# A change to a kernel

A Trainium2 kernel in raw Bass. Each change is traced through the code before it is run; then its result is given, and at the end why.

## The inputs

From the reference program:

~~~python
D_MODEL = 1024
BATCH = 1
SEQ = 2048
DEPTH = 1
DEC_BATCH = 8
DEC_SEQ = 8
PAST_LEN = 16384
PAGE_SIZE = 128
N_MIXERS = 2
SSM_WIDTH = D_MODEL // 2
SSM_GROUP = 16
SSM_GROUPS = SSM_WIDTH // SSM_GROUP
SSM_STATE = 64
SGU_WIDTH = D_MODEL
SGU_HEADS = 8
SGU_HEAD_DIM = SGU_WIDTH // SGU_HEADS
CHUNK = 128
N_EXPERT_GROUPS = 4
EXPERTS_PER_GROUP = 4
N_EXPERTS = N_EXPERT_GROUPS * EXPERTS_PER_GROUP
TOP_K = 2
D_EXPERT = D_MODEL // 4
EPS = 1e-6
kernel_name = "hybrid_s5_sgu_hmoe_step"
_drawn_inputs = setup_inputs
def setup_inputs(seed: int = 0) -> dict:
    key = jax.random.key(seed)
    ks = jax.random.split(key, 32)
    f32 = jnp.float32
    n = jnp.arange(SSM_STATE, dtype=f32)
    return {
        "x_prompt": _normal(ks[0], (BATCH, SEQ, D_MODEL), 1.0),
        "x_sample": _normal(ks[1], (DEC_BATCH, DEC_SEQ, D_MODEL), 1.0),
        "state_ssm_re": _normal(ks[2], (DEC_BATCH, SSM_GROUPS, SSM_STATE), 0.1),
        "state_ssm_im": _normal(ks[3], (DEC_BATCH, SSM_GROUPS, SSM_STATE), 0.1),
        "norm_mix": 1.0 + _normal(ks[4], (DEPTH, D_MODEL), 0.05),
        "norm_ffn": 1.0 + _normal(ks[5], (DEPTH, D_MODEL), 0.05),
        "norm_final": 1.0 + _normal(ks[6], (D_MODEL,), 0.05),
        "ssm_w_in": _normal(ks[7], (D_MODEL, SSM_WIDTH), D_MODEL ** -0.5),
        "ssm_lambda_re": -0.5 + _normal(ks[8], (SSM_GROUPS, SSM_STATE), 0.01),
        "ssm_lambda_im": math.pi * n[None, :] + _normal(ks[9], (SSM_GROUPS, SSM_STATE), 0.01),
        "ssm_log_step": jax.random.uniform(ks[10], (SSM_GROUPS,), f32, math.log(1e-3), math.log(1e-1)),
        "ssm_b_re": _normal(ks[11], (SSM_GROUPS, SSM_STATE, SSM_GROUP), (2 * SSM_GROUP) ** -0.5),
        "ssm_b_im": _normal(ks[12], (SSM_GROUPS, SSM_STATE, SSM_GROUP), (2 * SSM_GROUP) ** -0.5),
        "ssm_c_re": _normal(ks[13], (SSM_GROUPS, SSM_GROUP, SSM_STATE), (2 * SSM_STATE) ** -0.5),
        "ssm_c_im": _normal(ks[14], (SSM_GROUPS, SSM_GROUP, SSM_STATE), (2 * SSM_STATE) ** -0.5),
        "ssm_d": 1.0 + _normal(ks[15], (SSM_GROUPS, SSM_GROUP), 0.1),
        "ssm_w_out": _normal(ks[16], (SSM_WIDTH, 2 * D_MODEL), SSM_WIDTH ** -0.5),
        "sgu_w_in": _normal(ks[17], (D_MODEL, 2 * SGU_WIDTH), D_MODEL ** -0.5),
        "sgu_norm_g": 1.0 + _normal(ks[18], (SGU_WIDTH,), 0.05),
        "sgu_norm_b": _normal(ks[19], (SGU_WIDTH,), 0.02),
        "sgu_w_s": _normal(ks[20], (SGU_HEADS, CHUNK, CHUNK), CHUNK ** -0.5),
        "sgu_b_s": 1.0 + _normal(ks[21], (SGU_HEADS, CHUNK), 0.1),
        "sgu_w_out": _normal(ks[22], (SGU_WIDTH, D_MODEL), SGU_WIDTH ** -0.5),
        "moe_router_group": _normal(ks[23], (DEPTH, D_MODEL, N_EXPERT_GROUPS), D_MODEL ** -0.5),
        "moe_router_expert": _normal(ks[24], (DEPTH, D_MODEL, N_EXPERTS), D_MODEL ** -0.5),
        "moe_w_gate": _normal(ks[25], (DEPTH, N_EXPERTS, D_MODEL, D_EXPERT), D_MODEL ** -0.5),
        "moe_w_up": _normal(ks[26], (DEPTH, N_EXPERTS, D_MODEL, D_EXPERT), D_MODEL ** -0.5),
        "moe_w_down": _normal(ks[27], (DEPTH, N_EXPERTS, D_EXPERT, D_MODEL), D_EXPERT ** -0.5),
    }
def setup_inputs(seed=0):
    import zlib
    import numpy as np
    out = dict(_drawn_inputs(seed))
    spreads = {}
    factors = {}
    for name, (base, spread) in spreads.items():
        noise = np.random.default_rng([zlib.crc32(name.encode()), seed]).standard_normal(out[name].shape)
        drawn = base * np.exp(spread * noise) if base else spread * noise
        out[name] = jnp.asarray(drawn.astype(out[name].dtype))
    for name, factor in factors.items():
        out[name] = (out[name] * factor).astype(out[name].dtype)
    return out
~~~

## The kernel

This version passes the check below. Parts that the changes do not touch are left out, as marked.

~~~python
from contextlib import ExitStack
import concourse.bass as bass
from concourse import mybir
F32 = mybir.dt.float32
I32 = mybir.dt.int32
U32 = mybir.dt.uint32
F32R = mybir.dt.float32r
ALU = mybir.AluOpType
ACT = mybir.ActivationFunctionType
AX = mybir.AxisListType.X
ds = bass.ds
P = 128
D = 1024
SEQ, DECB, DECS = 2048, 8, 8
L = 8
NCH = DECB + SEQ // L
NP_CH = SEQ // L
NT = NCH * L
KD = D // P
W = 512
G, GC, ST = 32, 16, 64
PR = G // 2
CB = W // P
TT = -(-NT // P)
TF = NT // P
LAST = NT - TF * P
# ... lines 27 to 52 left out
TA = 1 + 2 * L
HALF = NP_CH // 2
FILLS = 1 + 2 * (G // 4)
K_AT, TURN_AT = 11, 13
# ... lines 57 to 60 left out
def hybrid_kernel(nc, x_rows, x_first, x_cols, s0, par, bc_in, d_in, gmix, gffn, gfin, w_in, w_out, w_route,
                  w_gu, w_dn, y_out, st_out):
    yD = nc.dram_tensor("y_by_block", (CB, P, 8, NCH), F32, kind="Internal").ap()
# ... lines 64 to 67 left out
    with outer:
        scope = [outer]
        def sb(name, shape, dt=F32):
            return scope[0].enter_context(nc.sbuf_tensor(name, shape, dt))
# ... lines 72 to 75 left out
        pbig = outer.enter_context(nc.psum_tensor("pbig", [P, 8, 512], F32))
# ... lines 77 to 93 left out
        U = sb("U", [P, G, NCH])
        FO = sb("FO", [P, 2, PR, DECB + 1])
        mix = ExitStack()
        scope[0] = mix
        E = sb("E", [P, 2, PR, L * GC])
# ... lines 99 to 111 left out
        F0 = sb("F0", [P, 2, PR, DECB])
# ... lines 113 to 142 left out
        w2 = sb("w2", [P, CB, 2 * D])
        bonly.close()
        mix.close()
        cst = ExitStack()
        scope[0] = cst
        w2H, w2L = [None] * 4, [None] * 4
# ... lines 149 to 155 stand in the diff
        place = sb("place", [P, 2, TT])
        high = sb("high", [P, 2, TT])
        tokf = sb("tokf", [P, TT])
        tokB = sb("tokB", [P, TT])
        desc = sb("desc", [P, 4])
        R1 = [sb(f"R1{i}", [P, TT]) for i in range(2)]
        ytail = sb("ytail", [P, 8, NCH])
        w2L[2] = sb("w2L2", [P, CB, 512], F32R)
        w2H[3] = sb("w2H3", [P, CB, 512], F32R)
        w2L[3] = sb("w2L3", [P, CB, 512], F32R)
        for n in (0, 1):
            w2H[n] = sb(f"w2H{n}", [P, CB, 512], F32R)
# ... lines 168 to 174 stand in the diff
        xnT = sb("xnT", [P, KD, P])
        ssq = sb("ssq", [P, TT])
        nv = sb("nv", [P, 8])
        nvi = sb("nvi", [P, 2], I32)
        R3 = [sb(f"R3{i}", [P, TT, 4]) for i in range(2)]
        R1 += [sb(f"R1{i}", [P, TT]) for i in range(2, 4)]
# ... lines 181 to 185 left out
        sel = sb("sel", [P, TT, 3])
        EX = sb("EX", [P, 2, TT, NE])
        EP = sb("EP", [P, TT, NE])
# ... lines 189 to 218 left out
        WR = sb("WR", [P, EW])
        est.close()
        wst.close()
# ... lines 222 to 230 stand in the diff
        S = {n: sem(n) for n in names}
        block = outer.enter_context(nc.Block())
# ... lines 233 to 251 left out
        def _(sp):
            def x_load(t):
                b, rows = t % 2, a_rows(t)
                if t >= 2:
                    sp.wait_ge(S["xl_done"], t - 1)
                sp.dma_start(xT[b][:, :, 0:rows], x_cols[t][:, :, 0:rows]).then_inc(S[f"x_in{b}"], 16)
            def row_load(t):
# ... lines 259 to 263 left out
                else:
                    h, j = divmod(t - 1, L)
                    k = j * NCH + DECB + h * HALF
                    src = x_rows[k:k + HALF, :]
                sp.dma_start(xrow[b][0:a_rows(t), :], src).then_inc(S[f"xrow_in{b}"], 16)
            sp.dma_start(PAR[:, :, :], par).then_inc(S["par_in"], 16)
            sp.dma_start(gm_sb[:, :], gmix).then_inc(S["gm_in"], 16)
# ... lines 271 to 289 stand in the diff
            for n in range(G // 8):
                sp.wait_ge(S["t_zero"], n + 1)
# ... lines 292 to 295 left out
            sp.wait_ge(S["tr_done"], FILLS)
            sp.dma_start(w2[:, :, :], w_out).then_inc(S["wout_in"], 16)
            sp.wait_ge(S["sq_done"], TA)
            sp.dma_start(gl_b, gfin.partition_broadcast(P)).then_inc(S["gl_in"], 16)
            for cb in range(CB - 1):
                sp.wait_ge(S["gelu_done"], 8 * (cb + 1))
                sp.dma_start(yD[cb], U[:, cb * 8:(cb + 1) * 8, :]).then_inc(S["y_stored"], 16)
                sp.wait_ge(S["y_stored"], 16 * (cb + 1))
                for g in range(8):
# ... lines 305 to 322 stand in the diff
            def c_load(t):
                b, rows = t % 2, rows_of(t)
                if t >= 2:
                    sp.wait_ge(S["x2_done"], t - 1)
                sp.dma_start(cut(xr[b], rows)[:, :], x_rows[t * P:t * P + rows, :]).then_inc(S[f"xr_in{b}"], 16)
            def c_store(t):
                b, rows = t % 2, rows_of(t)
# ... lines 330 to 335 stand in the diff
            sp.dma_start(tabD.rearrange("(p c) w -> p c w", p=P), tab[:, :, :]).then_inc(S["tab_clear"], 16)
            sp.wait_ge(S["w2_lo"], CB)
            sp.wait_ge(S["w2_hi"], CB)
# ... lines 339 to 341 left out
            for t in range(TT):
                c_store(t)
                if t + 2 < TT:
                    c_load(t + 2)
            sp.wait_ge(S["tab_in"], 16 * 2 * TT)
# ... lines 347 to 357 left out
        def _(pool):
# ... lines 359 to 390 left out
            pool.memset(pt[:, 0:1], 0.0).then_inc(S["wt_small"], 1)
            pool.wait_ge(S["wt_small"], 1)
# ... lines 393 to 395 left out
            cmul(F0[:, 0, :, :], F0[:, 1, :, :], s0_sb[:, 0, :, :], s0_sb[:, 1, :, :], pre, pim,
                 pt[:, 0:PR * DECB].rearrange("p (r k) -> p r k", k=DECB), None)
            pool.memset(pt[:, 0:1], 0.0).then_inc(S["f0_ready"], 1)
            pool.wait_ge(S["um_done"], TA)
            pool.wait_ge(S["xl_done"], TA)
            pool.memset(T[:, 0:8, :], 0.0).then_inc(S["t_zero"], 1)
            for b in range(SB):
                pool.memset(Sc[b][:, :, DECB:DECB + 1], 0.0).then_inc(S["sp_zero"], 1)
                pool.memset(Ss[b][:, :, 0:DECB + 1], 0.0).then_inc(S["sp_zero"], 1)
            def b_final(r):
                b = r % SB
                pool.wait_ge(S["turned_on"], 2 * r + 2)
                pool.tensor_tensor(FO[:, 0, r, DECB:DECB + 1], Sc[b][:, 0, NCH:NCH + 1], Ss[b][:, 1, NCH:NCH + 1], ALU.subtract).then_inc(S["fo_done"], 1)
                pool.tensor_tensor(FO[:, 1, r, DECB:DECB + 1], Sc[b][:, 1, NCH:NCH + 1], Ss[b][:, 0, NCH:NCH + 1], ALU.add).then_inc(S["fo_done"], 1)
            for r in range(PR):
# ... lines 411 to 432 stand in the diff
            pool.iota(tokB[:, :], [[P, TT]], base=int(BIG), channel_multiplier=1, allow_small_or_imprecise_dtypes=True).then_inc(S["consts"], 1)
            pool.iota(slotc[:, :], [[0, 1]], base=0, channel_multiplier=1, allow_small_or_imprecise_dtypes=True).then_inc(S["consts"], 1)
            def file_rows(t, batch):
                rows = P if t < TF else LAST
                pool.wait_ge(S["idx_done"], batch + 1)
# ... lines 438 to 460 stand in the diff
            pool.wait_ge(S["rl_evac"], TT)
            pool.wait_ge(S["st_stored"], 16)
            pool.wait_ge(S["dchc"], NC * TT)
            for b in range(2):
                pool.wait_ge(S[f"x2_st{b}"], 32 * (TF // 2 + 1 - b))
# ... lines 466 to 549 left out
        def _(act):
# ... lines 551 to 555 left out
            def x_hi(t):
# ... lines 557 to 560 left out
                act.activation(xH[b][:, :, 0:rows], xT[b][:, :, 0:rows], ACT.Copy).then_inc(S["xh_done"], 1)
            def x_root(t):
                b, rows = t % 2, a_rows(t)
                act.wait_ge(S[f"xrow_in{b}"], 16 * (t // 2) + 16)
                if t >= 1:
                    act.wait_ge(S["sq_done"], t)
                act.activation(xrow[b][0:rows, :], xrow[b][0:rows, :], ACT.Square, accum_out=asq[0:rows, t:t + 1]).then_inc(S["sq_done"], 1)
                act.wait_ge(S["sq_done"], t + 1)
                act.activation(rin[0:rows, t:t + 1], asq[0:rows, t:t + 1], ACT.Sqrt, scale=1.0 / D, bias=epsc[0:rows, :]).then_inc(S["std_done"], 1)
            def w1_hi(k):
                act.wait_ge(S[f"win{k}"], 16)
                act.activation(w1H[:, k, :], w1[:, k, :], ACT.Copy, scale=gm_sb[:, k:k + 1]).then_inc(S["w1_hi"], 1)
            def spread(q):
                act.wait_ge(S["tr_done"], q + 1)
                bank = pbig[:, 4 + q % 4, :]
                if q == 0:
                    act.wait_ge(S["w1_lo"], KD)
                    act.activation(U[:, :, 0:DECB], bank[:, 0:G * DECB].rearrange("p (g k) -> p g k", g=G), ACT.Copy).then_inc(S["ue_act"], 1)
                else:
                    h, f = divmod(q - 1, 8)
                    k = DECB + h * HALF
                    act.activation(U[:, 4 * f:4 * f + 4, k:k + HALF], bank.rearrange("p (g k) -> p g k", g=4), ACT.Copy).then_inc(S["ue_act"], 1)
            def x_scale(t):
# ... lines 584 to 587 left out
                if t == L + 1:
                    act.wait_ge(S["tr_done"], 9)
                act.wait_ge(S["um_done"], t + 1)
                act.activation(us[0:rows, :, L - 1 - j, :], pbig[0:rows, t % 4, :].rearrange("p (g c) -> p g c", c=GC), ACT.Copy,
                               scale=rin[0:rows, t:t + 1]).then_inc(S["us_done"], 1)
            def k_out():
                act.wait_ge(S["k_done"], 1)
                for n in range(G // 8):
                    rows = slice(2 * n * GC, (2 * n + 1) * GC)
                    for h in range(2):
                        act.activation(Kp[rows, :, :].rearrange("c (r h) k -> c r h k", h=2)[:, :, h, :],
# ... lines 599 to 605 stand in the diff
            w1_hi(1)
            act.wait_ge(S["c_g1"], 1)
            act.activation(AN[:, 3, :, :], AN[:, 1, :, :], ACT.Sin).then_inc(S["act_small"], 1)
            act.activation(AN[:, 4, :, :], AN[:, 2, :, :], ACT.Sin).then_inc(S["act_small"], 1)
            for k in range(2, KD):
# ... lines 611 to 623 stand in the diff
                        spread(q)
                if t == L + 3:
                    x_scale(t - 2)
                if t >= 1 and t != L + 2:
                    x_scale(t - 1)
# ... lines 629 to 641 stand in the diff
                    act.activation(U[:, 2 * r + g, :], pbig[:, 4 + 2 * (r % 2) + g, 0:NCH], ACT.Gelu_apprx_tanh).then_inc(S["gelu_done"], 1)
            def w2_hi(n):
# ... lines 644 to 654 stand in the diff
                r = slice(8 * h, 8 * h + 8)
                act.activation(CLn[:, r, :], CL[:, 0, r, GC:(L + 1) * GC], ACT.Copy, scale=-1.0).then_inc(S["cl_neg"], 1)
            act.wait_ge(S["um_done"], TA)
            act.wait_ge(S["xl_done"], TA)
            act.wait_ge(S["tr_done"], FILLS)
            act.wait_ge(S["k_full"], G // 8)
            for r in range(SB):
# ... lines 662 to 668 stand in the diff
                    b_head(r + SB)
            act.wait_ge(S["wout_in"], 16)
# ... lines 671 to 681 stand in the diff
                rows = P if t < TF else LAST
                if t >= 1:
                    act.wait_ge(S["x2_done"], t)
                    act.wait_ge(S["ssq_done"], t)
                for n in range(2):
                    act.wait_ge(S["a_done"], 4 * t + 1 + n)
                    act.activation(sg[0:rows, n * 512:(n + 1) * 512], pbig[0:rows, 2 + n, :], ACT.Sigmoid).then_inc(S["sig_done"], 1)
            def c_square(t):
                b, rows = t % 2, P if t < TF else LAST
                act.wait_ge(S["x2_done"], t + 1)
                act.activation(sg[0:rows, :], x2[b][0:rows, :], ACT.Square, accum_out=ssq[0:rows, t:t + 1]).then_inc(S["ssq_done"], 1)
            def c_turned(t):
                rows = P if t < TF else LAST
                for n in range(2):
                    act.wait_ge(S["xt_done"], 2 * t + n + 1)
                    if n == 0 and t >= 1:
                        act.wait_ge(S["rl_done"], t)
                    act.activation(xnT[:, 4 * n:4 * n + 4, 0:rows],
                                   pbig[:, 4 + n, :].rearrange("p (a m) -> p a m", a=4)[:, :, 0:rows], ACT.Copy).then_inc(S["xt_evac"], 1)
            def c_routed(t):
                rows = P if t < TF else LAST
                act.wait_ge(S["rl_done"], t + 1)
                act.wait_ge(S["dchc"], NC * t + NC)
                act.activation(logit[0:rows, t, :], pbig[0:rows, 6, 0:20], ACT.Copy,
                               scale=rr[0:rows, t:t + 1]).then_inc(S["rl_evac"], 1)
# ... lines 707 to 712 left out
            def cut_hi(to, c):
# ... lines 714 to 717 left out
                else:
                    act.activation(WH[:, ds(to + c * CW, CW)], WR[:, c * CW:(c + 1) * CW], ACT.Copy).then_inc(S["hi_split"], 1)
# ... lines 720 to 741 left out
            def e_x(s, b):
                if not early(s):
                    act.wait_ge(S["gu_done"], s - 1)
                for n in range(2):
                    act.wait_ge(S["xgt_done"], 2 * s + n + 1)
                    act.activation(xgH[b][:, 4 * n:4 * n + 4, :], pbig[:, 4 + n, :].rearrange("p (a m) -> p a m", a=4), ACT.Copy).then_inc(S["xgt_evac"], 1)
# ... lines 748 to 754 left out
            def e_ht_hi(s, b):
# ... lines 756 to 758 left out
                act.activation(hTH[b][:, :, :], pbig[:, 7, 0:2 * P].rearrange("p (a m) -> p a m", a=2), ACT.Copy).then_inc(S["ht_hi"], 1)
# ... lines 760 to 819 left out
        def _(pe):
# ... lines 821 to 832 left out
                    mm = pe.matmul(out, xL[b][:, k, 0:rows], w1H[:, k, :], start=False, stop=(k == KD - 1))
                mm.then_inc(S["um_done"], 1)
# ... lines 835 to 842 stand in the diff
                if q == 0:
                    pe.wait_ge(S["us8_in"], 16 * L)
                    for g in range(G):
                        mm = pe.transpose(bank[:, g * DECB:(g + 1) * DECB], us8[:, g, :, :].rearrange("p j c -> p (j c)"), ident[0:DECB, 0:DECB])
                else:
                    h, f = divmod(q - 1, 8)
                    if f == 0:
                        pe.wait_ge(S["us_done"], 1 + L + h * L)
                    for n in range(4):
                        g = 4 * f + n
                        mm = pe.transpose(bank[:, n * P:(n + 1) * P], us[:, g, :, :].rearrange("p j c -> p (j c)"), ident[:, :])
                mm.then_inc(S["tr_done"], 1)
            def k_groups():
                pe.wait_ge(S["cl_ready"], 1)
                pe.wait_ge(S["ue_act"], 9)
# ... lines 858 to 863 left out
                                               CL[h * ST:(h + 1) * ST, a, r, 0:L * GC], start=(a == 0), stop=(a == 1))
                mm.then_inc(S["k_done"], 1)
# ... lines 866 to 875 stand in the diff
                mm.then_inc(S["et_done"], 1)
# ... lines 877 to 883 stand in the diff
                        a_spread(q)
# ... lines 885 to 904 stand in the diff
                        mm = pe.matmul(pbig[h:h + ST, 2 * b + a, 0:NCH], E[:, a, r, h:h + ST], U[:, 2 * r + g, :], start=True, stop=True)
                mm.then_inc(S["v_done"], 1)
# ... lines 907 to 914 stand in the diff
                    pe.wait_ge(S["cl_neg"], r // 8 + 1)
                pe.wait_ge(S["sp_zero"], 2 * SB)
                pe.wait_ge(S["sp_head"], r + 1)
                if r >= 2:
                    pe.wait_ge(S["gelu_done"], 2 * r - 2)
                q = r % SB
                outs = [pbig[:, 4 + 2 * b + g, 0:NCH] for g in range(2)]
                for g in range(2):
                    pe.matmul(outs[g], T[:, 2 * r + g, :], U[:, 2 * r + g, :], start=True, stop=False)
                def part(table, states, last):
                    for g in range(2):
                        h = slice(g * ST, (g + 1) * ST)
                        mm = pe.matmul(outs[g], table[h, :], states[h, 0:NCH], start=False, stop=last)
                        if last:
                            mm.then_inc(S["y_done"], 1)
                pe.wait_ge(S["turned_on"], 2 * r + 1)
                for a in range(2):
                    part(CL[:, a, r, GC:(L + 1) * GC], Sc[q][:, a, :], False)
# ... lines 933 to 945 stand in the diff
                    if n == 2 or t == 0:
                        pe.wait_ge(S["ys_lo"], 2 * t + 1)
                    if t == 0:
                        pe.wait_ge(S["w2_lo"], (2, 3, 0, 1).index(n) + 1)
                    else:
                        pe.wait_ge(S["sig_done" if n >= 2 else "x2_done"], 2 * t - 3 + n if n >= 2 else t)
                    for k in ks:
                        if k == CB - 1:
                            pe.wait_ge(S["ys_lo"], 2 * t + 2)
                        pe.matmul(pbig[0:rows, n, :], ysH[b][:, k, 0:rows], w2H[n][:, k, :], start=(k == 0), stop=False)
                        pe.matmul(pbig[0:rows, n, :], ysH[b][:, k, 0:rows], w2L[n][:, k, :], start=False, stop=False)
                        mm = pe.matmul(pbig[0:rows, n, :], ysL[b][:, k, 0:rows], w2H[n][:, k, :], start=False, stop=(k == CB - 1))
                    if k == CB - 1:
                        mm.then_inc(S["a_done"], 1)
            def c_turn(t):
                b, rows = t % 2, P if t < TF else LAST
                pe.wait_ge(S["x2_done"], t + 1)
                for n in range(2):
                    if t >= 1:
                        pe.wait_ge(S["xt_evac"], 2 * t - 1 + n)
# ... lines 966 to 968 left out
                    mm.then_inc(S["xt_done"], 1)
            def c_logit(t):
                rows = P if t < TF else LAST
                pe.wait_ge(S["xt_evac"], 2 * t + 2)
                if t >= 1:
                    pe.wait_ge(S["rl_evac"], t)
                for k in range(KD):
                    mm = pe.matmul(pbig[0:rows, 6, 0:20], xnT[:, k, 0:rows], wr_sb[:, k, :], start=(k == 0), stop=(k == KD - 1))
                mm.then_inc(S["rl_done"], 1)
# ... lines 978 to 985 left out
            for t in range(TT):
                if t == 0:
                    c_proj(0, (2, 3, 0, 1), range(CB - 1))
                    c_proj(0, (2, 3, 0, 1), (CB - 1,))
                    pe.wait_ge(S["gelu_done"], G)
# ... lines 991 to 998 left out
                if t == 1:
                    pe.wait_ge(S["wr_scaled"], KD)
# ... lines 1001 to 1008 left out
            pe.matmul(pbig[:, 0, 0:NE], ones[:, :], EP[:, TF, :], start=False, stop=True).then_inc(S["tot_done"], 1)
# ... lines 1010 to 1095 left out
        def _(dve):
# ... lines 1097 to 1119 left out
            def x_lo(t):
                b, rows = t % 2, a_rows(t)
                dve.wait_ge(S["xh_done"], t + 1)
                tt(xL[b][:, :, 0:rows], xT[b][:, :, 0:rows], xH[b][:, :, 0:rows].bitcast(F32), ALU.subtract).then_inc(S["xl_done"], 1)
            def x_factor(t):
                rows = a_rows(t)
                dve.wait_ge(S["std_done"], t + 1)
                dve.reciprocal(rin[0:rows, t:t + 1], rin[0:rows, t:t + 1]).then_inc(S["rin_done"], 1)
            def spread(q):
                dve.wait_ge(S["tr_done"], q + 1)
                h, f = divmod(q - 1, 8)
                k = DECB + h * HALF
                dve.tensor_copy(U[:, 4 * f:4 * f + 4, k:k + HALF], pbig[:, 4 + q % 4, :].rearrange("p (g k) -> p g k", g=4)).then_inc(S["ue_dve"], 1)
# ... lines 1133 to 1200 left out
            def e_table(h, im):
                l, n = slice(4 * h, 4 * h + 4), [P, PR, 4, GC]
                bre, bim = (BB[:, a, :, :].unsqueeze(2).to_broadcast(n) for a in range(2))
                pre, pim = (PW[:, a, l, :].rearrange("p l r -> p r l").unsqueeze(3).to_broadcast(n) for a in range(2))
                out = E[:, im, :, 4 * h * GC:4 * (h + 1) * GC].rearrange("p r (l c) -> p r l c", c=GC)
                ta = p1[:, 0:4 * PR * GC].rearrange("p (r l c) -> p r l c", l=4, c=GC)
                ch.go(tt(ta, bre, pim if im else pre, ALU.mult))
                ch(tt(out, bim, pre if im else pim, ALU.mult))
                last = tt(out, ta, out, ALU.add if im else ALU.subtract)
                if h and im:
                    last.then_inc(S["e_ready"], 1)
                    dve.wait_ge(S["e_ready"], 1)
                else:
                    ch(last)
# ... lines 1215 to 1220 left out
            def turn_table(l, im, h=slice(0, PR)):
# ... lines 1222 to 1228 left out
                last = tt(out, tl, out, ALU.add if im else ALU.subtract)
                if n == NP_CH // 2 and im and h.stop == PR:
                    last.then_inc(S["tabs_ready"], 1)
                    dve.wait_ge(S["tabs_ready"], 1)
                else:
                    ch(last)
            for t in range(TA):
                if 1 <= t < TA - 1:
# ... lines 1237 to 1255 stand in the diff
                    k_diagonal()
# ... lines 1257 to 1271 stand in the diff
                b = r % 2
                v = pbig[:, 2 * b:2 * b + 2, DECB:NCH]
                dve.wait_ge(S["v_done"], r + 1)
                if r >= 1:
# ... lines 1276 to 1282 stand in the diff
                mg = mag8[:, r:r + 1].to_broadcast([P, NP_CH])
                for a in range(2):
                    dve.tensor_tensor_scan(r1[b][:, a, :], mg, z[:, a, :], 0.0, ALU.mult, ALU.add).then_inc(S["scan_done"], 1)
            def b_mix(r):
                b = r % 2
                dve.wait_ge(S["rot_done"], 2 * r + 2)
                if r >= 1:
                    dve.wait_ge(S["scan_done"], 2 * r - 1)
                tt(z[:, 0, :], r1[b][:, 0, :], r2[:, 1, :], ALU.add).then_inc(S["z_done"], 1)
                if r >= 1:
                    dve.wait_ge(S["scan_done"], 2 * r)
                tt(z[:, 1, :], r1[b][:, 1, :], r2[:, 0, :], ALU.subtract).then_inc(S["z_done"], 1)
            def b_turn(r):
                b, q = r % 2, r % SB
                if r >= SB:
                    dve.wait_ge(S["y_done"], 2 * (r - SB) + 2)
                    dve.wait_ge(S["fo_done"], 2 * (r - SB) + 2)
                dve.wait_ge(S["scan_done"], 2 * r + 2)
                tt(Sc[q][:, :, DECB + 1:NCH + 1], r1[b][:, :, :], turns(r)[0], ALU.mult).then_inc(S["turned_on"], 1)
                tt(Ss[q][:, :, DECB + 1:NCH + 1], r1[b][:, :, :], turns(r)[1], ALU.mult).then_inc(S["turned_on"], 1)
            b_rot(0)
            b_mix(0)
            for r in range(PR):
                if r + 1 < PR:
                    if r >= 1:
                        dve.wait_ge(S["turned_on"], 2 * r)
                    b_rot(r + 1)
                b_scan(r)
# ... lines 1311 to 1321 stand in the diff
                tt(w2L[n][:, :, :], w2[:, :, n * 512:(n + 1) * 512], w2H[n][:, :, :].bitcast(F32), ALU.subtract).then_inc(S["w2_lo"], 1)
            dve.wait_ge(S["turned_on"], 2 * PR)
# ... lines 1324 to 1329 stand in the diff
            dve.wait_ge(S["rt_in"], 32)
            dve.wait_ge(S["y_done"], G)
            for k in range(KD):
                ts(wr_sb[:, k, :], wr_sb[:, k, :], gf_p[:, k:k + 1], None, ALU.mult).then_inc(S["wr_scaled"], 1)
            dve.memset(rr[:, :], 0.0).then_inc(S["rr_zero"], 1)
            dve.wait_ge(S["rr_zero"], 1)
            def c_mix(t):
                b, rows = t % 2, P if t < TF else LAST
                at = [0]
                def lk(ins):
                    at[0] += 1
                    ins.then_inc(S["dchc"], 1)
                    dve.wait_ge(S["dchc"], NC * t + at[0])
                dve.wait_ge(S[f"xr_in{b}"], 8 * (t - b) + 16)
                if t >= 2:
                    dve.wait_ge(S[f"x2_st{b}"], 16 * (t - b))
                    dve.wait_ge(S["xt_done"], 2 * t - 2)
                dve.wait_ge(S["sig_done"], 2 * t + 2)
                dve.wait_ge(S["a_done"], 4 * t + 4)
# ... lines 1349 to 1351 left out
                dve.nop().then_inc(S["x2_done"], 1)
                dve.wait_ge(S["ssq_done"], t + 1)
# ... lines 1354 to 1369 left out
            def route_a(n):
# ... lines 1371 to 1373 left out
                dve.wait_ge(S["rl_evac"], hi)
# ... lines 1375 to 1387 left out
                tt(R3[0][:, T_, :], logit[:, T_, 0:NG], peak[0][:, B_, 0:1].to_broadcast([P, m, 4]), ALU.subtract).then_inc(S["exp_in"], 1)
# ... lines 1389 to 1441 left out
            def cut_piece(to, e, k):
                if k < KD:
                    w = ds(to + k * 2 * DE, 2 * DE)
                    dve.wait_ge(S["hi_split"], e * PIECES + (k + 1))
                    stt(WL[:, w], WR[:, k * 2 * DE:(k + 1) * 2 * DE], gf_p[:, k:k + 1], WH[:, w].bitcast(F32),
                        ALU.mult, ALU.subtract).then_inc(S["lo_split"], 1)
                else:
                    w = ds(to + UP_CUTS * CW, CW)
                    dve.wait_ge(S["hi_split"], e * PIECES + PIECES)
                    tt(WL[:, w], WR[:, UP_CUTS * CW:], WH[:, w].bitcast(F32), ALU.subtract).then_inc(S["lo_split"], 1)
# ... lines 1452 to 1455 left out
            for part in range(2):
                c_y_lo(1, part)
            for t in range(TT):
                if t == TF:
                    route_b(2)
                c_mix(t)
                if t + 2 < TT:
                    for part in range(2):
                        c_y_lo(t + 2, part)
                if t in ROUTE_B:
# ... lines 1466 to 1472 stand in the diff
            ne, nti, ntf, cum, mask, begs = tei[:, 0, :], tei[:, 1, :], te[:, 1, :], te[:, 2, :], te[:, 3, :], te[:, 4, :]
            e_, beg, e15, h_, u_, col, at_, nx, f_, g_ = (wv[:, k:k + 1] for k in range(10))
# ... lines 1475 to 1507 left out
            dve.wait_ge(S["st_stored"], 16)
            dve.wait_ge(S["rl_evac"], TT)
            def e_x_lo(s, b):
                for n in range(2):
# ... lines 1512 to 1514 left out
                    tt(xgL[b][:, 4 * n:4 * n + 4, :], pbig[:, 4 + n, :].rearrange("p (a m) -> p a m", a=4),
                       xgH[b][:, 4 * n:4 * n + 4, :].bitcast(F32), ALU.subtract).then_inc(S["xgt_lo"], 1)
# ... lines 1517 to 1521 left out
            def e_ht(s, b):
# ... lines 1523 to 1526 left out
                tt(hTL[b][:, :, :], ht, hTH[b][:, :, :].bitcast(F32), ALU.subtract).then_inc(S["ht_evac"], 1)
# ... lines 1528 to 1605 left out
        rows = np.concatenate([s.reshape(NCH - NP_CH, L, -1), p.reshape(NP_CH, L, -1)], 0)
# ... lines 1607 to 1655 left out
~~~

## The check

Each version is built for the chip and then run in the instruction-level simulator with its race detector on. The run must end, and the outputs must be finite and agree with the reference within bounds. A version can fail by a data race, a semaphore race, a deadlock, NaN or inf, wrong values, a read of memory that it has not written, or a refusal by the build. The simulator fills memory that was never written with NaN and refuses most reads of bytes that still belong to an earlier tile.

## Change 1, to the kernel above

~~~diff
--- before.py
+++ after.py
@@ -149,7 +149,6 @@
         w2H[2] = sb("w2H2", [P, CB, 512], F32R)
         ysH = [sb("ysH0", [P, CB, P], F32R)]
         ysL = [sb("ysL0", [P, CB, P], F32R)]
-        ys = [sb("ys0", [P, CB, P])]
         logit = sb("logit", [P, TT, 20])
         late = sb("late", [P, 2, TT])
         eid = sb("eid", [P, 2, TT])
@@ -168,7 +167,6 @@
             w2L[n] = sb(f"w2L{n}", [P, CB, 512], F32R)
         ysH.append(sb("ysH1", [P, CB, P], F32R))
         ysL.append(sb("ysL1", [P, CB, P], F32R))
-        ys.append(sb("ys1", [P, CB, P]))
         sg = sb("sg", [P, D])
         xr = [U[:, 24:G, :].rearrange("p g k -> p (g k)")[:, b * D:(b + 1) * D] for b in range(2)]
         x2 = [sb(f"x2{b}", [P, D]) for b in range(2)]
@@ -222,9 +220,9 @@
         names = """par_in gm_in bc_in win0 win1 win2 win3 win4 win5 win6 win7 rt_in gl_in dch act_small c_g1 c_pool eps_set ld_done
             x_in0 x_in1 xrow_in0 xrow_in1 w1_hi w1_lo xh_done xl_done sq_done std_done rin_done um_done us_done us8_in tr_done ue_act ue_dve
             kd_ready f0_ready ph_ready pws_ready pool_chain cl_ready e_ready wt_small tabs_ready k_done k_evac k_full et_done et_evac
-            t_zero t_in0 t_in1 t_in2 t_in3 v_done v_used rot_done z_done scan_done turned_on sp_zero sp_head cl_neg fo_done y_done gelu_done
-            y_stored y_in y_tail st_stored
-            wout_in w2_hi w2_lo ys_done ys_hi ys_lo a_done sig_done x2_done xr_in0 xr_in1 x2_st0 x2_st1 wr_scaled rr_zero xt_done xt_evac rl_done rl_evac ssq_done dchc
+            t_zero t_in0 t_in1 t_in2 t_in3 v_done rot_done z_done scan_done turned_on sp_zero sp_head cl_neg fo_done y_done gelu_done
+            y_stored yt_st0 yt_st1 yt_st2 yt_st3 y_in y_tail fo_raw fo_sum st_stored
+            wout_in w2_hi w2_lo ys_hi ys_lo a_done sig_done x2_done xr_in0 xr_in1 x2_st0 x2_st1 wr_scaled rr_zero xt_done xt_evac rl_done rl_evac ssq_done dchc
             dchd exp_d consts tab_set tab_clear d_ready pos_done pos_read idx_done tab_in tab_first tab_ready tot_done words_set words_done ctl_done exp_in rec_set
             gat0 gat1 gat2 gat3 xgt_done xgt_evac xgt_lo gu_done h_done sl_done ht_done ht_evac hi_split lo_split dn_done dn_evac wts0 wts1 wts2
 ag0 ag1 ag2 ag3 as0 as1 as2 as3 os0 os1 os2 os3 acc_sq mean_set root_set fo_done_e ht_hi""".split()
@@ -271,19 +269,21 @@
             x_load(0)
             for k in range(KD):
                 sp.dma_start(w1[:, k, :], w_in[:, k, :]).then_inc(S[f"win{k}"], 16)
+            x_load(1)
             for dst_, src in ((BC[:, :, :, :], bc_in), (s0_sb[:, :, :, :], s0), (d_sb[:, :], d_in)):
                 sp.dma_start(dst_, src).then_inc(S["bc_in"], 16)
+            x_load(2)
             row_load(0)
-            x_load(1)
             row_load(1)
             sp.dma_start(gf_p[:, :], gffn).then_inc(S["rt_in"], 16)
             sp.dma_start(wr_sb[:, :, :], w_route).then_inc(S["rt_in"], 16)
             for t in range(2, TA):
-                x_load(t)
+                if t >= 3:
+                    x_load(t)
                 row_load(t)
-                if t == 2:
+                if t in (4, 5):
                     sp.wait_ge(S["us_done"], 1)
-                    for j in range(L):
+                    for j in range(4 * t - 16, 4 * t - 12):
                         sp.dma_start(us8[:, :, L - 1 - j, :], us[j * DECB:(j + 1) * DECB, :, 0, :]).then_inc(S["us8_in"], 16)
             sp.wait_ge(S["um_done"], TA)
             sp.wait_ge(S["k_full"], G // 8)
@@ -305,18 +305,27 @@
                     sp.dma_start(U[g * GC:(g + 1) * GC, cb * 8:(cb + 1) * 8, :],
                                  yD[cb].rearrange("(i c) g k -> g c i k", c=GC)[g]).then_inc(S["y_in"], 16)
             cb = CB - 1
-            for q in range(4):
+            def tail_store(q):
                 sp.wait_ge(S["gelu_done"], 8 * cb + 2 * q + 2)
-                sp.dma_start(yD[cb][:, 2 * q:2 * q + 2, :], U[:, cb * 8 + 2 * q:cb * 8 + 2 * q + 2, :]).then_inc(S["y_stored"], 16)
-                if q == 0:
-                    sp.wait_ge(S["tabs_ready"], 1)
-                    sp.wait_ge(S["wt_small"], 1)
-                    sp.wait_ge(S["k_done"], 1)
-                sp.wait_ge(S["y_stored"], 16 * (cb + q + 1))
+                sp.dma_start(yD[cb][:, 2 * q:2 * q + 2, :], U[:, cb * 8 + 2 * q:cb * 8 + 2 * q + 2, :]).then_inc(S[f"yt_st{q}"], 16)
+            def tail_load(q):
+                sp.wait_ge(S[f"yt_st{q}"], 16)
                 for g in (2 * q, 2 * q + 1):
                     sp.dma_start(ytail[g * GC:(g + 1) * GC, :, :],
                                  yD[cb].rearrange("(i c) g k -> g c i k", c=GC)[g]).then_inc(S["y_tail"], 16)
+            tail_store(0)
+            tail_store(1)
+            sp.wait_ge(S["tabs_ready"], 1)
+            sp.wait_ge(S["wt_small"], 1)
+            sp.wait_ge(S["k_done"], 1)
+            tail_load(0)
+            tail_store(2)
+            tail_load(1)
+            tail_store(3)
+            tail_load(2)
+            tail_load(3)
             sp.wait_ge(S["fo_done"], 2 * PR)
+            sp.wait_ge(S["fo_sum"], 1)
             sp.dma_start(st_out, FO[:, :, :, :]).then_inc(S["st_stored"], 16)
             def rows_of(t):
                 return P if t < TF else LAST
@@ -330,6 +339,8 @@
                 sp.wait_ge(S["x2_done"], t + 1)
                 for xD in (x2D, sumD):
                     sp.dma_start(xD[t * P:t * P + rows, :], cut(x2[b], rows)[:, :]).then_inc(S[f"x2_st{b}"], 16)
+            for q in range(4):
+                sp.wait_ge(S[f"yt_st{q}"], 16)
             c_load(0)
             c_load(1)
             sp.wait_ge(S["tab_set"], 1)
@@ -411,22 +422,6 @@
                 if r < 3:
                     pool.memset(T[:, 8 * r + 8:8 * r + 16, :], 0.0).then_inc(S["t_zero"], 1)
                 b_final(r)
-            yflat = U[:, :, :].rearrange("p (b i) k -> p b (i k)", b=CB)
-            ylast = ytail[:, :, :].rearrange("p i k -> p (i k)")
-            def c_copy(t, part):
-                b, rows = t % 2, P if t < TF else LAST
-                if part == 0:
-                    if t == 0:
-                        pool.wait_ge(S["y_in"], 16 * (CB - 1) * 8)
-                        pool.wait_ge(S["v_done"], PR)
-                    if t >= 2:
-                        pool.wait_ge(S["ys_lo"], 2 * t - 2)
-                    pool.tensor_copy(ys[b][:, 0:CB - 1, 0:rows], yflat[:, 0:CB - 1, t * P:t * P + rows]).then_inc(S["ys_done"], 1)
-                else:
-                    if t == 0:
-                        pool.wait_ge(S["y_tail"], 16 * 8)
-                    pool.tensor_copy(ys[b][:, CB - 1, 0:rows], ylast[:, t * P:t * P + rows]).then_inc(S["ys_done"], 1)
-            c_copy(0, 0)
             pool.wait_ge(S["y_done"], G)
             pool.iota(desc[:, :], [[-1, 4]], base=4, channel_multiplier=0, allow_small_or_imprecise_dtypes=True).then_inc(S["consts"], 1)
             pool.iota(tokf[:, :], [[P, TT]], base=0, channel_multiplier=1, allow_small_or_imprecise_dtypes=True).then_inc(S["consts"], 1)
@@ -438,23 +433,11 @@
                 for c in range(2):
                     pool.indirect_dma_start(tabD, bass.IndirectOffsetOnAxis(ap=at_rec[0:rows, c, t:t + 1], axis=0),
                                             rec[0:rows, c, t, :], None).then_inc(S["tab_in"], 16)
-            c_copy(0, 1)
-            for part in range(2):
-                c_copy(1, part)
             ch(pool.memset(tab[:, :, :], 0.0))
             pool.iota(tab[:, :, SUM_AT:OUT_AT + 1].bitcast(U32), [[0, COLS], [0, 2]], base=int(BIG), channel_multiplier=0).then_inc(S["tab_set"], 1)
-            for t in range(2, 15):
-                for part in range(2):
-                    c_copy(t, part)
             pool.wait_ge(S["tab_clear"], 16)
-            for t in range(0, 4):
+            for t in range(0, 7):
                 file_rows(t, 0)
-            for part in range(2):
-                c_copy(15, part)
-            for t in range(4, 7):
-                file_rows(t, 0)
-            for part in range(2):
-                c_copy(16, part)
             for n, (lo, hi) in enumerate(BATCHES[1:]):
                 for t in range(lo, hi):
                     file_rows(t, n + 1)
@@ -599,7 +582,7 @@
                                        pbig[rows, 6 + h, :].rearrange("p (g k) -> p g k", g=4), ACT.Copy).then_inc(S["k_evac"], 1)
             def turned(f):
                 act.wait_ge(S["et_done"], f + 1)
-                act.activation(E[:, :, 2 * f:2 * f + 2, :], pbig[:, 6 + f % 2, :].rearrange("p (a r m) -> p a r m", a=2, r=2), ACT.Copy).then_inc(S["et_evac"], 1)
+                act.activation(E[:, :, 2 * f:2 * f + 2, :], pbig[:, 4 + f % 4, :].rearrange("p (a r m) -> p a r m", a=2, r=2), ACT.Copy).then_inc(S["et_evac"], 1)
             act.wait_ge(S["gm_in"], 16)
             x_hi(0)
             w1_hi(0)
@@ -611,13 +594,11 @@
                 w1_hi(k)
             act.wait_ge(S["eps_set"], 1)
             x_hi(1)
-            x_root(0)
-            x_root(1)
             for t in range(TA):
                 if 1 <= t < TA - 1:
                     x_hi(t + 1)
-                    x_root(t + 1)
-                if t == 3:
+                x_root(t)
+                if t == 7:
                     spread(0)
                 if t in (L + 2, L + 3):
                     for q in range(4 * (t - L) - 7, 4 * (t - L) - 3):
@@ -629,13 +610,13 @@
                 if t == K_AT + 1:
                     k_out()
                 if t > TURN_AT:
-                    turned(2 * (t - 1 - TURN_AT))
-                    turned(2 * (t - 1 - TURN_AT) + 1)
+                    for f in range(3 * (t - 1 - TURN_AT), min(3 * (t - TURN_AT), PR // 2)):
+                        turned(f)
             x_scale(TA - 1)
-            turned(PR // 2 - 2)
-            turned(PR // 2 - 1)
-            for q in range(10, FILLS, 2):
+            for q in range(10, FILLS):
                 spread(q)
+            yflat = U[:, :, :].rearrange("p (b i) k -> p b (i k)", b=CB)
+            ylast = ytail[:, :, :].rearrange("p i k -> p (i k)")
             def b_gelu(r):
                 for g in range(2):
                     act.wait_ge(S["y_done"], 2 * r + g + 1)
@@ -644,11 +625,16 @@
                 act.activation(w2H[n][:, :, :], w2[:, :, n * 512:(n + 1) * 512], ACT.Copy).then_inc(S["w2_hi"], 1)
             def c_y_hi(t, part):
                 b, rows = t % 2, P if t < TF else LAST
-                act.wait_ge(S["ys_done"], 2 * t + part + 1)
+                if t == 0 and part == 0:
+                    act.wait_ge(S["y_in"], 16 * (CB - 1) * 8)
+                if t == 0 and part == 1:
+                    act.wait_ge(S["y_tail"], 16 * 8)
                 if t >= 2 and part == 0:
                     act.wait_ge(S["a_done"], 4 * t - 4)
-                k = slice(0, CB - 1) if part == 0 else slice(CB - 1, CB)
-                act.activation(ysH[b][:, k, 0:rows], ys[b][:, k, 0:rows], ACT.Copy).then_inc(S["ys_hi"], 1)
+                if part == 0:
+                    act.activation(ysH[b][:, 0:CB - 1, 0:rows], yflat[:, 0:CB - 1, t * P:t * P + rows], ACT.Copy).then_inc(S["ys_hi"], 1)
+                else:
+                    act.activation(ysH[b][:, CB - 1, 0:rows], ylast[:, t * P:t * P + rows], ACT.Copy).then_inc(S["ys_hi"], 1)
             def b_head(r):
                 act.activation(Sc[r % SB][:, :, 0:DECB], s0_sb[:, :, r, :], ACT.Copy).then_inc(S["sp_head"], 1)
             def cl_turned(h):
@@ -662,7 +648,13 @@
                 b_head(r)
             for h in range(2):
                 cl_turned(h)
+            def fo_raw(r):
+                act.wait_ge(S["v_done"], r + 1)
+                act.activation(FO[:, :, r, 0:DECB], pbig[:, 2 * (r % 2):2 * (r % 2) + 2, 0:DECB], ACT.Copy).then_inc(S["fo_raw"], 1)
+            fo_raw(0)
+            fo_raw(1)
             for r in range(PR - 2):
+                fo_raw(r + 2)
                 b_gelu(r)
                 if r + SB < PR:
                     act.wait_ge(S["y_done"], 2 * r + 2)
@@ -671,11 +663,11 @@
             act.wait_ge(S["v_done"], PR)
             w2_hi(2)
             b_gelu(PR - 2)
+            c_y_hi(0, 0)
             act.wait_ge(S["turned_on"], 2 * PR)
-            w2_hi(3)
-            c_y_hi(0, 0)
             b_gelu(PR - 1)
             act.wait_ge(S["y_done"], G)
+            w2_hi(3)
             w2_hi(0)
             w2_hi(1)
             def c_gate(t):
@@ -835,8 +827,10 @@
             def a_spread(q):
                 if 4 <= q < 9:
                     pe.wait_ge(S["ue_act"], q - 3)
-                elif q >= 13:
-                    pe.wait_ge(S["ue_dve" if q % 2 else "ue_act"], (q - 11) // 2 if q % 2 else 9 + (q - 12) // 2)
+                elif q == 13:
+                    pe.wait_ge(S["ue_dve"], 1)
+                elif q >= 14:
+                    pe.wait_ge(S["ue_act"], q - 4)
                 if q == 9:
                     pe.wait_ge(S["et_evac"], PR // 2)
                 bank = pbig[:, 4 + q % 4, :]
@@ -866,10 +860,12 @@
             def e_spread(f):
                 if f == 0:
                     pe.wait_ge(S["e_ready"], 1)
+                    pe.wait_ge(S["ue_act"], 9)
+                if f == 2:
                     pe.wait_ge(S["k_evac"], G // 4)
-                if f >= 2:
-                    pe.wait_ge(S["et_evac"], f - 1)
-                bank = pbig[:, 6 + f % 2, :]
+                if f >= 4:
+                    pe.wait_ge(S["et_evac"], f - 3)
+                bank = pbig[:, 4 + f % 4, :]
                 for a in range(2):
                     for r in range(2):
                         mm = pe.transpose(bank[:, (2 * a + r) * P:(2 * a + r + 1) * P], E[:, a, 2 * f + r, :], ident[:, :])
@@ -877,7 +873,7 @@
             pe.wait_ge(S["c_pool"], 1)
             for t in range(TA):
                 a_tile(t)
-                if t == 2:
+                if t == 6:
                     a_spread(0)
                 if t in (L + 1, L + 2):
                     for q in range(4 * (t - L) - 3, 4 * (t - L) + 1):
@@ -885,20 +881,19 @@
                 if t == K_AT:
                     k_groups()
                 if t >= TURN_AT:
-                    e_spread(2 * (t - TURN_AT))
-                    e_spread(2 * (t - TURN_AT) + 1)
-            for q in range(9, FILLS):
-                a_spread(q)
+                    for f in range(3 * (t - TURN_AT), min(3 * (t - TURN_AT) + 3, PR // 2)):
+                        e_spread(f)
             def b_state(r):
                 b = r % 2
                 if r == 0:
                     pe.wait_ge(S["ue_act"], 9)
                     pe.wait_ge(S["et_evac"], PR // 2)
-                if r % 2 == 0:
-                    q = 9 + r // 2
-                    pe.wait_ge(S["ue_dve" if q % 2 else "ue_act"], (q - 7) // 2 if q % 2 else 9 + (q - 8) // 2)
+                    pe.wait_ge(S["ue_dve"], 1)
+                if r % 2 == 0 and r >= 2:
+                    pe.wait_ge(S["ue_act"], 9 + r // 2)
                 if r >= 2:
-                    pe.wait_ge(S["v_used"], r - 1)
+                    pe.wait_ge(S["rot_done"], 2 * r - 2)
+                    pe.wait_ge(S["fo_raw"], r - 1)
                 for a in range(2):
                     for g in range(2):
                         h = g * ST
@@ -907,8 +902,7 @@
             def b_out(r):
                 b = r % 2
                 if r == 0:
-                    pe.wait_ge(S["ue_act"], 13)
-                    pe.wait_ge(S["ue_dve"], 4)
+                    pe.wait_ge(S["ue_act"], 16)
                 if r % 4 == 0:
                     pe.wait_ge(S[f"t_in{r // 4}"], 16 * L)
                 if r % 8 == 0:
@@ -933,13 +927,19 @@
                 pe.wait_ge(S["turned_on"], 2 * r + 2)
                 part(CL[:, 1, r, GC:(L + 1) * GC], Ss[q][:, 0, :], False)
                 part(CLn[:, r, :], Ss[q][:, 1, :], True)
+            for q in range(9, 12):
+                a_spread(q)
             b_state(0)
+            a_spread(12)
             b_state(1)
+            for q in range(13, FILLS):
+                a_spread(q)
             for r in range(PR):
                 if r + 2 < PR:
                     b_state(r + 2)
                 b_out(r)
-            pe.wait_ge(S["v_used"], PR)
+            pe.wait_ge(S["rot_done"], 2 * PR)
+            pe.wait_ge(S["fo_raw"], PR)
             def c_proj(t, ns, ks=range(CB)):
                 b, rows = t % 2, P if t < TF else LAST
                 for n in ns:
@@ -1237,19 +1237,18 @@
                     x_lo(t + 1)
                 if t == 0:
                     powers()
-                    x_factor(0)
                 if t == 1:
                     inputs_turned()
                 if 2 <= t < 6:
                     c_table(*divmod(t - 2, 2))
-                if 6 <= t < 10:
-                    if t == 6:
-                        dve.wait_ge(S["tr_done"], 1)
-                    e_table(*divmod(t - 6, 2))
-                if t == 10:
+                if t == 6:
                     dve.wait_ge(S["wt_small"], 1)
                     for im in range(2):
                         turn_table(5, im)
+                if 7 <= t < 11:
+                    if t == 7:
+                        dve.wait_ge(S["tr_done"], 1)
+                    e_table(*divmod(t - 7, 2))
                 if t in (11, 12):
                     turn_table(6, t - 11)
                 if t == K_AT + 2:
@@ -1257,15 +1256,12 @@
                 if t >= 13:
                     h, im = divmod(t - 13, 2)
                     turn_table(7, im, slice(h * hp, (h + 1) * hp))
-                if t + 1 < TA:
-                    x_factor(t + 1)
-            for q in range(9, FILLS, 2):
-                spread(q)
+                x_factor(t)
+            spread(9)
             dve.wait_ge(S["f0_ready"], 1)
             dve.wait_ge(S["um_done"], TA)
             dve.wait_ge(S["xh_done"], TA)
             dve.wait_ge(S["k_full"], G // 8)
-            dve.wait_ge(S["tr_done"], FILLS)
             def turns(r):
                 return [WT[:, a:a + 1, r, :].to_broadcast([P, 2, NP_CH]) for a in range(2)]
             def b_rot(r):
@@ -1276,7 +1272,6 @@
                     dve.wait_ge(S["z_done"], 2 * r)
                 tt(r1[b][:, :, :], v, turns(r)[0], ALU.mult).then_inc(S["rot_done"], 1)
                 tt(r2[:, :, :], v, turns(r)[1], ALU.mult).then_inc(S["rot_done"], 1)
-                tt(FO[:, :, r, 0:DECB], pbig[:, 2 * b:2 * b + 2, 0:DECB], F0[:, :, r, :], ALU.add).then_inc(S["v_used"], 1)
             def b_scan(r):
                 b = r % 2
                 dve.wait_ge(S["z_done"], 2 * r + 2)
@@ -1311,11 +1306,16 @@
                 if r + 1 < PR:
                     b_mix(r + 1)
                 b_turn(r)
+            yflat = U[:, :, :].rearrange("p (b i) k -> p b (i k)", b=CB)
+            ylast = ytail[:, :, :].rearrange("p i k -> p (i k)")
             def c_y_lo(t, part):
                 b, rows = t % 2, P if t < TF else LAST
                 dve.wait_ge(S["ys_hi"], 2 * t + part + 1)
-                k = slice(0, CB - 1) if part == 0 else slice(CB - 1, CB)
-                tt(ysL[b][:, k, 0:rows], ys[b][:, k, 0:rows], ysH[b][:, k, 0:rows].bitcast(F32), ALU.subtract).then_inc(S["ys_lo"], 1)
+                if part == 0:
+                    k, y = slice(0, CB - 1), yflat[:, 0:CB - 1, t * P:t * P + rows]
+                else:
+                    k, y = CB - 1, ylast[:, t * P:t * P + rows]
+                tt(ysL[b][:, k, 0:rows], y, ysH[b][:, k, 0:rows].bitcast(F32), ALU.subtract).then_inc(S["ys_lo"], 1)
             def w2_lo(n):
                 m = (2, 3, 0, 1).index(n)
                 dve.wait_ge(S["w2_hi"], m + 1)
@@ -1324,6 +1324,9 @@
             dve.wait_ge(S["fo_done"], 2 * PR)
             w2_lo(2)
             c_y_lo(0, 0)
+            dve.wait_ge(S["fo_raw"], PR)
+            tt(FO[:, :, :, 0:DECB], FO[:, :, :, 0:DECB], F0[:, :, :, :], ALU.add).then_inc(S["fo_sum"], 1)
+            dve.wait_ge(S["fo_sum"], 1)
             w2_lo(3)
             w2_lo(0)
             w2_lo(1)
@@ -1466,7 +1469,6 @@
                     route_b(ROUTE_B.index(t))
                 if t in ROUTE_A:
                     route_a(ROUTE_A.index(t))
-            dve.wait_ge(S["ys_done"], TT)
             dve.wait_ge(S["st_stored"], 16)
             route_a(3)
             route_b(3)
~~~

### Trace

1. Hunks in order.
 - `ys0`/`ys1` are removed, so later tiles shift by 2 KiB, then 4 KiB.
 - Semaphores: `v_used`, `ys_done` go; `yt_st0..3`, `fo_raw`, `fo_sum` come.
 - SP: x loads go earlier, `us8` copies move to t = 4, 5, the tail is split into `tail_store`/`tail_load`, and `c_load` waits on `yt_st`.
 - Pool: `c_copy` is gone.
 - ACT: `turned` uses banks 4 to 7, `x_root(t)` moves into the loop, `spread(0)` goes to t = 7, spreads 10..16 are all ACT's, `c_y_hi` reads U/ytail, `fo_raw` is new, `w2_hi(3)` comes later.
 - PE: spread and `b_state` waits and order.
 - DVE: table order, `spread(9)` only, the `tr_done` wait dropped, `c_y_lo` reads U/ytail, one final FO add.

2. Start-up. `x_load(2)` waits `xl_done` 1 and now precedes `row_load(0)`. Does that close a circle? `xl_done` 1 needs `x_hi(0)`, and no printed line before it needs a row. `x_root(0)` is at ACT t = 0, after row 0 can arrive. `x_scale(t-1)` follows `x_root(t)`; `x_factor(t-1)` needs only `std_done` t. No circle in the printed lines; DVE's own preamble is left out.

3. `us8`. t = 4 gives j = 0..3 and t = 5 gives j = 4..7, so eight copies and `us8_in` 128. `x_scale(0)` at ACT t = 1 gives `us_done` 1. PE's `a_spread(0)` after tile 6 waits 128. Index 0 of `us` is written again by `x_scale(8)` at ACT t = 9; `spread(0)` at t = 7 has waited `tr_done` 1, which follows the copies. Closed.

4. Turned E. PE t = 13 does f = 0..2, t = 14 does 3..5, t = 15 does 6, 7, t = 16 none; ACT does the same one trip later. f = 0, 1 use banks 4, 5 after `ue_act` 9; f = 2 uses bank 6 after `k_evac` 8; f = 4 reuses bank 4 after `et_evac` 1; f = 7 reuses bank 7 after 4. All eight are evacuated inside ACT's loop. Closed.

5. Late spreads. q = 9..16 use banks 5, 6, 7, 4, 5, 6, 7, 4. q = 9 waits `et_evac` 8 and `us_done` 17; q = 13 waits `ue_dve` 1 (bank 5); q = 14, 15, 16 wait `ue_act` 10, 11, 12, which are q = 10, 11, 12. ACT's total is 9 + 7 = 16, what `b_out(0)` waits. `b_state(2)` needs groups 4, 5 from q = 10: 9 + 1 = 10. `b_state(14)` needs q = 16: 16. Banks 0 to 3 were drained at `us_done` 17. Closed.

6. DVE drops `tr_done` FILLS. `v_done` 1 no longer implies it, as `a_spread(12..16)` follow `b_state(0)`. Do `r1`, `r2`, `z` share bytes with `us`? Their allocations are left out, so this stays open and carries no finding.

7. Semaphore progress in the state loop. `fo_raw(0)`, `fo_raw(1)` need `v_done` 2, which PE reaches before `a_spread(13)`. `b_state(2)` waits `rot_done` 2 and `fo_raw` 1; `b_state(15)` waits `rot_done` 28 and `fo_raw` 14. In ACT trip r, `fo_raw(r+2)` precedes `b_gelu(r)`; PE issues `b_state(r+2)` before `b_out(r)`. The last is `fo_raw(15)` at r = 13, total 16. No deadlock.

8. The new PSUM read. `pbig[:, 2 * (r % 2):2 * (r % 2) + 2, 0:DECB]` is read by ACT after `act.wait_ge(S["v_done"], r + 1)`. DVE's `b_rot(r)` reads `pbig[:, 2 * b:2 * b + 2, DECB:NCH]` twice after `dve.wait_ge(S["v_done"], r + 1)`. For r = 0 both engines read banks 0, 1 on all four quadrants; for r = 1, banks 2, 3; for r = 15, banks 2, 3 again. Do disjoint columns save it? The Trainium skill's PSUM page says no: ScalarE and VectorE reading one bank and quadrant together is a collision, disjoint columns and reads against reads included, and colliding reads mostly return wrong data.

9. Does any wait separate those two? ACT waits only `v_done`; DVE waits `v_done` and `z_done`. PE waits for both (`rot_done`, `fo_raw`) before overwriting, which orders PE against each but not ACT against DVE. At r = 2 both engines are released by one increment, `v_done` 3, if both have arrived. The removed add was on DVE, hence in queue order with `b_rot`. No printed line closes this; whether the two really overlap depends on timing.

10. FO values. `fo_sum` waits `fo_raw` 16, then adds F0 in place; SP stores after `fo_sum` 1 and `fo_done` 32. F0 is now read after `w2_lo(2)` and `c_y_lo(0, 0)`, whose tiles lie in the re-used region. F0's offset depends on lines left out, so whether they overlap cannot be formed.

11. ytail shift. E holds 2·16·128·4 = 16384 bytes at the start of the re-used region. Ahead of ytail now stand `w2H2` 8192, `ysH0` 2048, `ysL0` 2048, `logit` 1360 and under 1 KiB of small tiles, so ytail starts inside E. When are E's reads over? `tail_load(0)` follows `tail_store(1)`, which waits `gelu_done` 28, hence `b_out(13)`, issued after `b_state(15)`. The TensorE page says matmuls complete in program order. Closed.

12. `ysH0` and `ysL0` also lie under E. `c_y_hi(0, 0)` follows `act.wait_ge(S["v_done"], PR)`, and `c_y_lo(0, 0)` follows `turned_on` 32, hence all `v_done`. For t = 2, `a_done` 4 frees slot 0; t = 16 waits 60. The `yflat` reads stop at group 23, while `xr` writes groups 24 to 31 after all four `yt_st` waits. Closed.

13. Tail counts. `y_in` 16·3·8 = 384; `y_tail` 4·2·16 = 128; each `yt_st` reaches 16 once, from one DMA. Pool loses `c_copy` with every `ys_done` wait printed. Four more semaphores net is small. DVE reads U, ytail and `ysH` in SBUF only, all legal operands.

14. Weighing. Counts, loop splits, E's reuse and the tail hold. Open through omitted allocations: `r1`/`z` against `us`, and F0 against the new tiles. The concrete fault is step 8: two engines on one PSUM bank with nothing between them, first possible at r = 0. A check that admits two reads would let it through, so this is likely rather than certain. Forecast: a PSUM bank conflict between `fo_raw` and `b_rot`.

Verdict before the run: it fails with a data race (chance of passing: 46 in 100).

### Result

The version failed with a data race.

~~~text
PsumBankConflict: PSUM bank conflict (core 0): Activation READ(pbig) and the earlier DVE READ(pbig) both use PSUM bank 0, partitions 0-31, and nothing orders them: the earlier instruction is DVE instruction #162 and engine Activation is only synchronized with DVE instructions through #160.
Prior Instruction I-24334 : DVE TensorTensor out=[dt.float32@r2_set:[[512, 128], [1, 512]]] in=[dt.float32@pbig_set+8:[[4096, 128], [512, 2], [1, 256]], dt.float32@WT_set+4096:[[8192, 128], [0, 2], [1, 256]]] op=AluOpType.mult  update:S[rot_done]++1
Current Instruction I-4459 : ACT Activation wait:S[v_done]>=1 out=[dt.float32@FO_set:[[288, 128], [144, 2], [1, 8]]] in=[dt.float32@pbig_set:[[4096, 128], [512, 2], [1, 8]], 0, 1, 0] func=ActivationFunctionType.Copy  update:S[fo_raw]++1
~~~

## Trying a fix

Steps 8 and 9 found this fault: ACT's `fo_raw` read of `pbig` bank 0 is unordered against DVE instruction #162, the `r2` product in `b_rot`. A repair must make `fo_raw(r)` wait for both rotations; one wait there serves every r without holding DVE.

~~~diff
--- before.py
+++ after.py
@@ -651,4 +651,5 @@
             def fo_raw(r):
                 act.wait_ge(S["v_done"], r + 1)
+                act.wait_ge(S["rot_done"], 2 * r + 2)
                 act.activation(FO[:, :, r, 0:DECB], pbig[:, 2 * (r % 2):2 * (r % 2) + 2, 0:DECB], ACT.Copy).then_inc(S["fo_raw"], 1)
             fo_raw(0)
~~~

`rot_done` at 2r + 2 means both DVE reads of pair r are over; PE's `fo_raw` wait orders ACT's read before the bank's next use. `b_rot(r + 2)` needs `b_turn(r)`, whose `y_done` and `gelu_done` needs lie in earlier ACT trips, so no circle is expected. What may still show is the late read of `F0` against re-used bytes such as `w2L2` or `w2H3`, since its offset is left out. Passing is more likely than not. Chance of passing: 76 in 100.

The patched version failed with a data race.

~~~text
RaceCondition: Single-core race (core 0)
WRITE(ysH1) without proper synchronization with prior op READ(F0) which is DVE instruction #291, but this WRITE is only synchronized with DVE instructions through #288.
Prior Instruction I-24632 : DVE TensorTensor wait:S[fo_raw]>=16 out=[dt.float32@FO_set:[[288, 128], [9, 32], [1, 8]]] in=[dt.float32@FO_set:[[288, 128], [9, 32], [1, 8]], dt.float32@F0_set:[[256, 128], [1, 256]]] op=AluOpType.add  update:S[fo_sum]++1
Current Instruction I-4608 : ACT Activation out=[dt.float32r@ysH1_set:[[512, 128], [1, 384]]] in=[dt.float32@U_set+128:[[8448, 128], [2112, 3], [1, 128]], 0, 1, 0] func=ActivationFunctionType.Copy  update:S[ys_hi]++1
~~~

### A second try, on top of the first

The bank conflict is gone, and a fault that it hid now shows. DVE instruction #291, the single `FO` add that signals `fo_sum`, reads `F0`. ACT's write of `ysH1`, which is `c_y_hi(1, 0)`, lies on those bytes and is ordered only behind DVE #288. Before the change each `b_rot(r)` read `F0`, and `c_copy`'s `ys_done`, with the `turned_on` wait, stood ahead of that write. The change moved the read behind `w2_lo(2)` and `c_y_lo(0, 0)`, past ACT's `turned_on` wait. ACT must see `fo_sum` 1 before `c_y_hi(1, 0)`. `F0` takes 1024 bytes, so beside the 2048-byte `ysH1` it can reach only `w2L1` or `ysL1`, both written by DVE after its own `fo_sum` wait.

~~~diff
--- before.py
+++ after.py
@@ -630,4 +630,6 @@
                 if t == 0 and part == 1:
                     act.wait_ge(S["y_tail"], 16 * 8)
+                if t == 1 and part == 0:
+                    act.wait_ge(S["fo_sum"], 1)
                 if t >= 2 and part == 0:
                     act.wait_ge(S["a_done"], 4 * t - 4)
~~~

The wait puts ACT's `ysH1` write behind the only late reader of `F0`. `fo_sum` itself needs `fo_raw` 16, `w2_hi` 1 and `ys_hi` 1 from ACT, all issued before `c_y_hi(1, 0)`, plus `turned_on` and `fo_done`, so no circle forms. It rises once, to 1, so the count is exact. The remaining risk is another shifted tile, such as `sg` or `x2`, over bytes still in use; passing is likely. Chance of passing: 80 in 100.

The patched version passed the check.

The run confirms the waits on `rot_done` and `fo_sum` together. The wait on `rot_done` without the other is the first try, which failed on `F0`; the wait on `fo_sum` was not tested alone, and the patched version was not run on a chip. The patch cures both faults. It gives up the overlap of the copy with `b_rot(r)`, and `b_gelu(r)` now stands behind `b_rot(r + 2)`. "A repair must make `fo_raw(r)` wait" is too strong: `b_rot(r)` could wait for `fo_raw` instead. "ACT must see `fo_sum` 1" is too strong as well: any order that ends the read of `F0` before the write of `ysH1` would do.

## Why change 1 failed

In the passing kernel the `FO` add from `pbig` stood on DVE, after both multiplies in the same queue, so the two readers of a bank never ran together.

The deciding rule is printed in the Trainium skill's PSUM page: two engines may not touch one bank and quadrant at once. The page measured an error status and mostly wrong read data, so a chip run is exposed whenever the reads overlap.

The second fault turns on re-used bytes: a new tile may be written only after the last reader of the old one. Before the change `F0` was read inside `b_rot`, ahead of `b_turn(15)` in DVE's queue, so ACT's `act.wait_ge(S["turned_on"], 2 * PR)` covered every read of it. The single add comes after DVE's last `turned_on` increment, so that wait no longer reaches it.

The trace in hindsight. Steps 8 and 9 decided the first fault, and they hold. Recounted: `et_evac` 8, `ue_act` 16, `gelu_done` 28, `y_tail` 128, four more semaphores. Step 14's doubt whether a check admits two reads is settled by the message. Steps 6 and 10 rested on left-out allocations. The patched version leaves step 6's dropped wait dropped and passes, so no simulator fault appears there. Step 10's `F0` doubt pointed the right way: the first try's run shows `F0` under `ysH1`. The `w2_lo(2)` and `c_y_lo(0, 0)` that step 10 named still come before the add in the patched version. Step 12 followed slot 0 and never examined the first write of `ysH1`. Step 11 weighed only `E`, although `ytail` at 8448 bytes runs past its end.

To carry over. When a PSUM read moves from one engine's queue to another, check that the new reader is ordered against every remaining reader of the same bank and quadrant, not only against the matmul that fills it and the one that overwrites it. When a read moves later in its queue, check also that each wait which used to cover it still does before its bytes are re-used.
